# A change to a kernel

A Trainium2 kernel in raw Bass. Each change is traced through the code before it is run; then its result is given, and at the end why.

## The inputs

From the reference program:

~~~python
D_MODEL = 1024
BATCH = 1
SEQ = 256
DEPTH = 1
A_HEADS = 8
A_HEAD_DIM = 64
A_WIDTH = A_HEADS * A_HEAD_DIM
MOBA_BLOCK = 256
MOBA_TOPK = 3
MOBA_Q_CHUNK = 32
REL_BUCKETS = 32
REL_MAX_DIST = 128
B_HEADS = 8
B_HEAD_DIM = 64
B_WIDTH = B_HEADS * B_HEAD_DIM
DECAY_LORA = 64
AAA_LORA = 64
GATE_LORA = 160
GN_EPS = 64e-5
COL_A = 3 * A_WIDTH
COL_B = 3 * B_WIDTH + DECAY_LORA + AAA_LORA + GATE_LORA
COL_G = 2 * D_MODEL
TOTAL_IN = COL_A + COL_B + COL_G
PEER_HEADS = 8
PEER_NKEYS = 128
PEER_EXPERTS = PEER_NKEYS * PEER_NKEYS
PEER_TOPK = 16
PEER_QDIM = 256
PEER_HALF = PEER_QDIM // 2
PEER_CHUNK = 128
RMS_EPS = 1e-6
NEG = -1e30
kernel_name = 'moba_rwkv7_peer_hybrid'
_drawn_inputs = setup_inputs
def setup_inputs(seed: int = 0) -> dict:
    key = jax.random.key(seed)
    ks = jax.random.split(key, 26)
    f32 = jnp.float32
    L = DEPTH
    def nrm(k, shape, scale):
        return jax.random.normal(k, shape, f32) * scale
    ratio = jnp.arange(B_WIDTH, dtype=f32) / (B_WIDTH - 1)
    return {
        'x': nrm(ks[0], (BATCH, SEQ, D_MODEL), 1.0),
        'norm1_g': 1.0 + nrm(ks[1], (L, D_MODEL), 0.02),
        'w_in': nrm(ks[2], (L, D_MODEL, TOTAL_IN), D_MODEL ** -0.5),
        'rwkv_mu': jax.random.uniform(ks[3], (L, COL_B), f32),
        'w0': (-6.5 + 5.0 * ratio ** 0.85)[None, :] + nrm(ks[4], (L, B_WIDTH), 0.1),
        'w_lora_up': nrm(ks[5], (L, DECAY_LORA, B_WIDTH), 0.1),
        'a0': nrm(ks[6], (L, B_WIDTH), 0.1),
        'a_lora_up': nrm(ks[7], (L, AAA_LORA, B_WIDTH), AAA_LORA ** -0.5),
        'g_lora_up': nrm(ks[8], (L, GATE_LORA, B_WIDTH), GATE_LORA ** -0.5),
        'k_k': 0.85 + nrm(ks[9], (L, B_WIDTH), 0.05),
        'k_a': 1.0 + nrm(ks[10], (L, B_WIDTH), 0.05),
        'r_k': nrm(ks[11], (L, B_HEADS, B_HEAD_DIM), 0.1),
        'lnx_g': 1.0 + nrm(ks[12], (L, B_WIDTH), 0.02),
        'lnx_b': nrm(ks[13], (L, B_WIDTH), 0.02),
        'w_proj_a': nrm(ks[14], (L, A_WIDTH, D_MODEL), A_WIDTH ** -0.5),
        'w_proj_b': nrm(ks[15], (L, B_WIDTH, D_MODEL), B_WIDTH ** -0.5),
        'w_out': nrm(ks[16], (L, D_MODEL, D_MODEL), D_MODEL ** -0.5),
        'norm2_g': 1.0 + nrm(ks[17], (L, D_MODEL), 0.02),
        'peer_wq': nrm(ks[18], (L, D_MODEL, PEER_HEADS * PEER_QDIM), D_MODEL ** -0.5),
        'peer_subkeys': nrm(ks[19], (L, PEER_HEADS, 2, PEER_NKEYS, PEER_HALF), PEER_HALF ** -0.5),
        'peer_u': nrm(ks[20], (L, PEER_EXPERTS, D_MODEL), D_MODEL ** -0.5),
        'peer_v': nrm(ks[21], (L, PEER_EXPERTS, D_MODEL), 0.5),
        'rel_bias': nrm(ks[22], (A_HEADS, REL_BUCKETS), 0.5),
        'normf_g': 1.0 + nrm(ks[23], (D_MODEL,), 0.02),
    }
def setup_inputs(seed=0):
    import zlib
    import numpy as np
    out = dict(_drawn_inputs(seed))
    spreads = {}
    factors = {'lnx_g': 2.976, 'lnx_b': 2.873, 'normf_g': 2.902}
    for name, (base, spread) in spreads.items():
        noise = np.random.default_rng([zlib.crc32(name.encode()), seed]).standard_normal(out[name].shape)
        drawn = base * np.exp(spread * noise) if base else spread * noise
        out[name] = jnp.asarray(drawn.astype(out[name].dtype))
    for name, factor in factors.items():
        out[name] = (out[name] * factor).astype(out[name].dtype)
    return out
~~~

## The kernel

This version passes the check below. Parts that the changes do not touch are left out, as marked.

~~~python
import math
from contextlib import ExitStack
import concourse.bass as bass
from concourse import mybir
F32 = mybir.dt.float32
F32R = mybir.dt.float32r
F16 = mybir.dt.float16
U32 = mybir.dt.uint32
ALU = mybir.AluOpType
ACT = mybir.ActivationFunctionType
AX_X = mybir.AxisListType.X
P = 128
T = 256
NT = T // P
# ... lines 15 to 17 left out
HD = 64
W = HEADS * HD
# ... lines 20 to 60 left out
LEVELS = [2, 4, 8, 16, 32, 64]
NCONST = C_LV + 64 * (len(LEVELS) - 2)
STEPS = 4 * len(LEVELS)
def block_program(nc, x_t, w_in, w_proj, w_out, w_q, u_t, u_rows, v_t, vecs, gain_row, lora_wa, lora_g, rel_bias_t, bucket_onehot,
                  consts, subkeys_t, out):
    with ExitStack() as ctx:
        def sb(name, shape, dt=F32):
            return ctx.enter_context(nc.sbuf_tensor(name, shape, dt))
        def sem(name):
            return ctx.enter_context(nc.semaphore(name))
# ... lines 71 to 114 left out
        PS = ctx.enter_context(nc.psum_tensor("PS", [P, 8, 512], F32))
        bias_dram = nc.dram_tensor("bias_rows", [HEADS, 512], F32, kind="Internal").ap()
        ident = con[:, C_ID:C_ID + P]
# ... lines 118 to 129 left out
        def area(a, n, *shape):
            v = arena[:, a:a + n]
            if len(shape) == 2:
                return v.rearrange("p (a b) -> p a b", b=shape[1])
            if len(shape) == 3:
                return v.rearrange("p (a b c) -> p a b c", b=shape[1], c=shape[2])
            return v
# ... lines 137 to 146 left out
        R0 = 8192
        ones, x_rms, x_root_sb = i1T[:, 0:P], gT[:], i2T[:]
        warm = nc.alloc_sbuf_tensor_at("warm", [P, T], F32R, offset=early_at + 12 * T)
        uh = nc.alloc_sbuf_tensor_at("uh", [P, KT, T], F32R, offset=arena_at + 4 * (R0 + 4096))
        ul = nc.alloc_sbuf_tensor_at("ul", [P, KT, T], F32R, offset=arena_at + 4 * (R0 + 6144))
        sq = area(R0 + 10240, 2048, KT, T)
        xn = area(R0 + 15360, 2048, KT, T)
# ... lines 154 to 157 left out
        vtokA = area(5120, 1024, NT, W)
        PT2 = area(7168, 1024, HEADS, P)
        PT01 = hot[:].rearrange("p a b c d -> p (a b c d)").rearrange("p (h k) -> p h k", h=HEADS)
        mixw, mixg = area(R0 + 21504, 256, 1, T), area(R0 + 21760, 512, 2, T)
        kB, vB, rB = area(R0 + 16384, 1024, CT, T), area(R0 + 17408, 1024, CT, T), area(R0 + 18432, 1024, CT, T)
        mix = [mixw[:, 0, :]] + [kB[:, c, :] for c in range(CT)] + [mixg[:, c, :] for c in range(2)]
        mix += [rB[:, c, :] for c in range(CT)] + [vB[:, c, :] for c in range(CT)]
        rowsb = area(R0 + 1024, 512)
        relb = area(R0 + 1536, 8)
        lwa = area(R0 + 22528, 512)
        lg0 = area(R0 + 23040, 512)
        lg1 = area(R0 + 23552, 512)
        bonehot = area(R0 + 24064, 512)
        def slot(n):
            return area(R0 + 1024 * n, 1024, CT, T)
        gB, bonus, bh, kh, vtok = slot(0), slot(1), slot(4), slot(5), area(R0 + 6144, 1024, NT, W)
        KR = area(R0 + 2048, 2048, CT, 2, T)
        tokk = area(R0 + 7168, 512)
        tokb = area(R0 + 7680, 512)
        lw, aB = slot(8), slot(9)
        Lz = area(R0 + 10240, CT * 257, CT, 257)
        scan_ones, mids = PS[:, 3, T:2 * T], PS[:, 3, 0:20].rearrange("p (c n) -> p c n", n=5)
        fall_0 = area(R0 + 11524, 8, CT, NT)
        kk, k2 = area(R0 + 13324, 1024, CT, T), area(R0 + 14348, 1024, CT, T)
        grow = PS[:, 4:6, :].rearrange("p b (c t) -> p (b c) t", c=2)
        fall = PS[:, 6:8, :].rearrange("p b (c n t) -> p (b c) n t", c=2, n=2)
        tmp, rk = area(R0 + 19456, 1024, CT, T), area(R0 + 20480, 1024, CT, T)
        mats = area(R0 + 8192, 8192, 16, 4, P)
        S32 = area(R0 + 16896, 512, 8, HD)
        S8, W8, WT = area(R0 + 16384, 512, 8, HD), area(R0 + 17408, 512, 8, HD), area(R0 + 18432, 512, 8, HD)
        VT = [area(R0 + 19456, 512, 8, HD), area(R0 + 20480, 512, 8, HD)]
# ... lines 189 to 194 stand in the diff
        coef = area(0, P * TD, P, TD)
        rows_at = [area(P * TD + D * n, D) for n in ROW_BLOCKS]
        staged = area(P * TD + 3 * D, 2 * P, 2, P)
        row_tokens = area(P * TD + 3 * D + 2 * P, KT * TG, KT, TG)
        repeated = [xrep[:], area(P * TD + 4 * D, D)]
# ... lines 200 to 202 left out
        S = area(22528, 4096, 2, 16, P)
# ... lines 204 to 210 left out
        result = area(16384, 2048, NT, D)
# ... lines 212 to 216 left out
            return a.rearrange("p a (j b) -> p (a j) b", b=4 * n)[:, :, n:3 * n]
        def staying(a, n):
            return a.rearrange("p a (j k n) -> p (a j) k n", k=4, n=n)[:, :, 0::3, :]
        def half_rows(d):
            return slice(HD * d, HD * d + HD)
        def half_block(a, d, crosses):
            at = HD // 2 * (d != crosses)
            return a[half_rows(d), :, at:at + HD // 2]
        def level_bank(q):
# ... lines 226 to 231 stand in the diff
            return a.rearrange("p c (n t) -> p c n t", t=P)
        def columns(a, m):
            return a[..., ::-1] if chunk_head(m)[1] else a
        def bcast4(a):
            return con[:, a:a + P].unsqueeze(1).to_broadcast([P, 4, P])
        landed = [sem(f"unit_landed{j}") for j in range(RAW)]
        more_landed = [sem(f"value_unit_landed{j}") for j in range(RAW)]
        hi_made = sem("hi_made")
        lo_dve = sem("lo_made_by_vector")
        lo_pool = sem("lo_made_by_gpsimd")
# ... lines 242 to 252 stand in the diff
        xh_made, xl_dve, xl_pool = sem("xh_made"), sem("xl_made_by_vector"), sem("xl_made_by_gpsimd")
        inv_made, root_made = sem("inverse_made"), sem("root_made")
        kk_root, gn_root, kk_ps, kk_made = sem("kk_root"), sem("gn_root"), sem("kk_sums"), sem("kk_made")
        keep_made, mix_half, gates_bulk = sem("keep_made"), sem("mix_half"), sem("gates_bulk")
# ... lines 257 to 260 left out
        vA_sb = sem("vA_sb")
# ... lines 262 to 270 left out
        flip_ps, flip_sb = sem("flip_ps"), sem("flip_sb")
        turned_made = sem("turned_keys_made")
        xt_dve, masks_ps = sem("xt_made_by_vector"), sem("inverse_masks_copied")
        kept = sem("unchanged_columns_kept")
        p1_act = sem("p1_copied_by_scalar")
        p1_ps, p1_sb, x_ps, x_sb = sem("p1_ps"), sem("p1_sb"), sem("x_ps"), sem("x_sb")
# ... lines 277 to 312 left out
        def copied(g):
            return 2 + g + 1 - len([u for u in MIX_AT + list(range(26, 30)) if u <= g])
# ... lines 315 to 331 left out
        def _(sp):
            def load(src, j):
                sp.dma_start(raw[:, j, :], src).then_inc(landed[j], 16)
# ... lines 335 to 340 left out
            for dst, src in ((bonehot[0:33], bucket_onehot), (relb[0:32, 0:8], rel_bias_t), (lwa, lora_wa),
                             (lg0, lora_g[0:P]), (lg1[0:GLORA - P], lora_g[P:GLORA])):
                sp.dma_start(dst, src).then_inc(lora_in, 16)
            sp.dma_start(con[:, C_M4:NCONST], consts[:, C_M4:NCONST]).then_inc(mask_in, 16)
            for g in range(RAW, U_PROJ):
                sp.wait_ge(unit_done, g - 3)
# ... lines 347 to 353 left out
                if 0 <= q < 4:
                    h0, qt = 4 * (q // 2), q % 2
                    src = bass.AP(bias_dram.tensor, 512 * h0 + T - P - qt * P, [[1, P], [512, 4], [1, P + P * qt]])
                    sp.dma_start(Sb[:, h0:h0 + 4, P * qt:P * qt + P + P * qt], src).then_inc(bias_in, 16)
            for g in range(U_PROJ, U_OUT):
                sp.wait_ge(unit_done, g - 3)
                load(w_proj[g - U_PROJ], g % 4)
            for g in range(U_OUT, U_Q):
                sp.wait_ge(unit_done, g - 3)
                load(w_out[g - U_OUT], g % 4)
            for g in range(U_Q, U_U):
                sp.wait_ge(unit_done, g - 3)
# ... lines 366 to 369 left out
            def load_expert(i, j):
                sp.wait_ge(unit_done, 4 * i + (U_U + j - 3))
                load(u_t[4 * i + j], (U_U + j) % 4)
            copies = [(n, times, q) for n, times in enumerate(REPEATS) for q in range(times)]
# ... lines 374 to 384 left out
            for m, copy in enumerate(copies):
                load_expert(2 + m // 4, m % 4)
                if copy[2]:
                    rows_repeated(*copy)
# ... lines 389 to 393 left out
            for m, copy in enumerate(copies):
                load_expert(SPREAD_AT + m // 4, m % 4)
                picks_spread(*copy)
# ... lines 397 to 401 left out
            for j in range(RAW):
                sp.wait_ge(unit_done, U_V + j - 3)
# ... lines 404 to 408 left out
            with sp.Fori(1, NKEYS // 8) as i:
                for j in range(2 * RAW):
                    sp.wait_ge(unit_done, 8 * i + (U_V + j - 7))
                    load_value(8 * i + j, j)
            for tile in range(NT):
# ... lines 414 to 417 left out
        def _(pe):
# ... lines 419 to 446 left out
            def spread_rms(bank):
                pe.wait_ge(root_made, 1)
                for t in range(NT):
                    last = mm(PS[:, bank, P * t:P * t + P], rms[:, t:t + 1].to_broadcast([P, P]), ident, start=True,
                              stop=True)
                last.then_inc(rms_ps, 1)
            def low_part_made(n):
                def wait(k):
                    if n == 0:
                        pe.wait_ge(xl_dve, k + 1)
                    elif k < XL_POOL:
# ... lines 458 to 461 left out
            pe.sem_inc(act_evac, 2)
            pe.sem_inc(hot_ps, 2)
            pe.wait_ge(ones_made, 2)
            for _ in range(16):
                mm(PS[:, 3, 0:224], warm[:, 0:P], warm[:, 0:224], start=True, stop=True)
            for q in range(4):
                pe.wait_ge(sq_dve, q + 1)
                for k in (2 * q, 2 * q + 1):
                    last = mm(PS[:, 7, 0:T], ones, sq[:, k, :], start=(k == 0), stop=(k == KT - 1))
            last.then_inc(ss_ps, 1)
            def low_last(g):
# ... lines 473 to 486 left out
                last.then_inc(unit_done, 1)
# ... lines 488 to 502 left out
            def in_unit(g, tile_ready=None):
# ... lines 504 to 507 left out
                elif before and before[-1] in MIX_AT:
                    pe.wait_ge(mix_made, MIX_AT.index(before[-1]) + 1)
                elif before:
                    pe.wait_ge(act_evac, copied(before[-1]))
                if g == GATE_AT[0]:
                    pe.wait_ge(mid_made, 1)
                if g in WIDE:
                    wide_product(unit_bank(g), g % 4, xb, g + 1 - LO_FIRST).then_inc(unit_done, 1)
                elif g < PLAIN_UNITS:
                    low_weights_last(g, uh, ul).then_inc(unit_done, 1)
                else:
                    low_weights_last(g, xh, xl, tile_ready).then_inc(unit_done, 1)
# ... lines 520 to 538 left out
            def head_sums(banks, src, done):
                for c in range(CT):
                    last = mm(PS[:, banks[c // 2], T * (c % 2):T * (c % 2) + T], blk, src[:, c, :], start=True,
# ... lines 542 to 565 left out
            pe.wait_ge(act_evac, copied(GATE_AT[2]))
            for bank, src, n in ((6, vB, 0), (7, vB, 1), (2, kh, 0), (3, bh, 0)):
                for c in range(CT):
                    o, tokens = PS[:, bank, P * c:P * c + P], src[:, c, P * n:P * n + P]
                    last = mm(o, tokens, centred, start=True, stop=True) if bank > 3 else nc.tensor.transpose(o, tokens, ident)
                last.then_inc(tok_ps, 1)
            pe.wait_ge(bon_made, 1)
            for k in range(0, 16, 2):
# ... lines 574 to 577 left out
                for half, src in ((0, kh), (T, bh)):
                    for m in (MAT_ORDER[k], MAT_ORDER[k + 1]):
                        n, b, c = chunk_head(m)
                        t = slice(P * n, P * n + P)
                        mm(PS[:, 4 + (k + b // HD) % 4, half:half + T], src[b:b + HD, c, t],
# ... lines 583 to 586 left out
            def value_unit(g):
                splits_ready(g, lo_pool, g + 1 - LO_FIRST)
                for k in (2 * (g - 26), 2 * (g - 26) + 1):
                    c = slice(W * (k % 2), W * (k % 2) + W)
                    for n in range(NT):
# ... lines 592 to 595 left out
                last.then_inc(unit_done, 1)
# ... lines 597 to 600 left out
            for h in range(HEADS):
                b, c = HD * (h % 2), h // 2
                bank = S_BANKS[h % 4]
                if h == 3:
                    pe.wait_ge(xt_dve, 1)
                if h >= 4:
                    pe.wait_ge(sc_sb, h - 3)
# ... lines 608 to 614 stand in the diff
                    for d in range(2):
                        yield m, half_rows(d), 1 - d if s >= STEPS - 4 else d
            def level_out(s, m, d):
                return PS[half_rows(d), 4 + s % 4, HD * (m % 2):HD * (m % 2) + HD]
# ... lines 619 to 624 stand in the diff
                                  stop=True)
# ... lines 626 to 635 stand in the diff
                    pe.wait_ge(p1_sb, s + 1)
                else:
                    pe.wait_ge(p1_act, s + 1 - (STEPS - 8))
                for m, rows, side in level_blocks(s):
                    last = mm(level_out(s, m, side), P1[rows, m, :], VT[s // 4 % 2][rows, m, :], start=True, stop=True)
                last.then_inc(x_ps, 1)
            def right_sides(n, *cs):
                for c in cs:
                    for b in (0, HD):
                        m, value = 8 * n + c + b // 16, vtok[:, n, P * c + b:P * c + b + HD]
                        for d in range(2):
                            o = PS[half_rows(d), 2 + b // HD, HD * c:HD * c + HD]
                            last = mm(o, mats[:, m, 0, half_rows(d)], value, start=(c == 0), stop=(n == 0), skip_group_check=True)
                for c in cs if n else ():
                    for b in (0, HD):
                        keys = turned[HD:P, c, :] if b else KR[0:HD, c, 0, P:T]
                        for d in range(2):
                            o = PS[half_rows(d), 2 + b // HD, HD * c:HD * c + HD]
# ... lines 654 to 660 stand in the diff
                if s >= 1:
                    first_product(s - 1)
                if s >= 2:
                    second_product(s - 2)
            pe.wait_ge(vA_sb, 2)
            right_sides(0, 0, 1)
            first_product(STEPS - 1)
            second_product(STEPS - 2)
            right_sides(0, 2, 3).then_inc(g_ps, 1)
            second_product(STEPS - 1)
            def p_turned(*heads):
                pe.wait_ge(vA_sb, 2)
                for h in heads:
# ... lines 674 to 676 left out
                    for n in range(3):
                        last = nc.tensor.transpose(PS[:, 6 + h % 2, P * n:P * n + P], Sb[:, h, P * n:P * n + P], ident)
                    last.then_inc(pt_ps, 1)
            for n in range(NT):
                if n:
                    pe.wait_ge(st_sb, 2)
                    pe.wait_ge(turned_made, 1)
                if n:
                    right_sides(n, *range(CT)).then_inc(g_ps, 1)
                units(31 + 3 * n)
                if n:
                    p_turned(4, 5)
                pe.wait_ge(g_sb, n + 1)
                pe.wait_ge(x_sb, STEPS)
                for c in range(CT):
                    for h in range(2):
                        right = slice(W // 2 * h + HD * c, W // 2 * h + HD * c + HD)
                        mm(PS[half_rows(h), 4, right], WT[half_rows(h), 4 * n + c, :], Gs[half_rows(h), right], start=True, stop=True)
                for c in range(CT):
                    for h in range(2):
                        right = slice(W // 2 * h + HD * c, W // 2 * h + HD * c + HD)
                        last = mm(PS[half_rows(1 - h), 4, right], (VT[1] if h else VA)[:, 4 * n + c, :], Gs[:, right], start=True,
# ... lines 699 to 716 left out
            for c in range(CT):
                for n in range(NT):
                    heads = [(c + b // 16, b, PS[b:b + HD, 6 + c // 2, T * (c % 2) + P * n:T * (c % 2) + P * n + P])
                             for b in (0, HD)]
                    for h, b, o in heads:
                        m = 8 * n + h
                        mm(o, vtok[:, n, P * c + b:P * c + b + HD], columns(mats[:, m, 1, :], m), start=(c % 2 == n == 0),
                           stop=False, skip_group_check=True)
                    for h, b, o in heads:
                        m = 8 * n + h
                        last = mm(o, nSK[:, n, HD * h:HD * h + HD], columns(mats[:, m, 3, :], m), start=False, stop=(n == 0),
# ... lines 728 to 735 left out
            for h in range(HEADS):
                b, c = HD * (h % 2), h // 2
                o = PS[b:b + HD, 2 + c // 2, T * (c % 2):T * (c % 2) + T]
                mm(o, vtokA[:, 0, HD * h:HD * h + HD], PT01[:, h, :], start=True, stop=False)
                last = mm(o[:, P:T], vtokA[:, 1, HD * h:HD * h + HD], PT2[:, h, :], start=False, stop=True)
# ... lines 741 to 748 left out
            for g in range(U_PROJ, U_OUT):
                k = g - U_PROJ
                splits_ready(g, lo_pool, g + 1 - LO_FIRST)
                if k == 2:
                    pe.wait_ge(act_evac, 2 + evacs)
# ... lines 754 to 756 left out
                product(PS[:, PROJ_BANKS[k % 4], T:2 * T], g % 4, oh, ol, 4, 8).then_inc(unit_done, 1)
            for g in range(U_OUT, U_Q):
# ... lines 759 to 764 left out
                product(PS[:, OUT_BANKS[k % 4], 0:T], g % 4, xh, xl,
                        tile_ready=(lambda k: pe.wait_ge(y_made, k + 1)) if k == 0 else None).then_inc(unit_done, 1)
            def query_unit(i, j, tile_ready=None, first=False):
# ... lines 768 to 776 left out
                elif first:
# ... lines 778 to 786 left out
                last.then_inc(unit_done, 1)
            pe.wait_ge(act_evac, ACT_IN + 2)
# ... lines 789 to 794 left out
            for t in range(NT):
# ... lines 796 to 819 left out
            def expert_unit(i, j, tile_ready=None):
# ... lines 821 to 831 left out
                last.then_inc(unit_done, 1)
            def gathered_rows():
                pe.wait_ge(row_tokens_made, 1)
                for k in range(KT):
                    o = PS[0:TG, 2 + k // 4, P * (k % 4):P * (k % 4) + P]
                    last = nc.tensor.transpose(o, row_tokens[:, k, :], ident)
# ... lines 838 to 857 left out
            with pe.Fori(1, PICKS_AT + 1) as i:
                for j in range(4):
                    pe.wait_ge(act_evac, 4 * i + (evacs + 2 + j - 3))
                    expert_unit(i, j)
            pe.wait_ge(picks_made, 1)
            for b, src in ((2, i1s), (3, i2s), (6, bvs)):
                for n in range(NT):
                    last = nc.tensor.transpose(PS[:, b, P * n:P * n + P], src[:, n, :], ident)
                last.then_inc(picks_ps, 1)
            with pe.Fori(PICKS_AT + 1, FIRST // 4) as i:
                for j in range(4):
                    pe.wait_ge(act_evac, 4 * i + (evacs + 2 + j - 3))
                    expert_unit(i, j)
            pe.wait_ge(picks_sb, 3)
            for j in range(4):
                pe.wait_ge(act_evac, evacs + 2 + FIRST + j - 3)
# ... lines 874 to 897 left out
            def whole_unit(i, j):
# ... lines 899 to 904 left out
                last.then_inc(unit_done, 1)
# ... lines 906 to 915 left out
            low_value(0, KT - 1, u=0).then_inc(unit_done, 1)
# ... lines 917 to 922 left out
            last.then_inc(unit_done, 1)
# ... lines 924 to 931 left out
            def turned_out(c):
                pe.wait_ge(tail_made, max(c, 1 if c < 4 else 3) + 1)
                for n in range(NT):
                    last = nc.tensor.transpose(PS[:, OUT_AT[c // 4][n], P * (c % 4):P * (c % 4) + P],
                                               xT[:, c, P * n:P * n + P], ident)
                last.then_inc(fin_ps, 1)
            for c in range(KT):
# ... lines 939 to 948 left out
                for n, columns_of in enumerate(COLUMNS):
# ... lines 950 to 957 left out
        def _(act):
            def make_hi(G, j):
                act.wait_ge(landed[j], 16 * G + 16)
                nc.scalar.copy(hi[:, j, :], raw[:, j, :]).then_inc(hi_made, 1)
# ... lines 962 to 966 left out
            def operand_high(n, k0=0, k1=KT):
                for k in range(k0, k1):
                    act.wait_ge(scaled, KT * n + (k if n else k | 1) + 1)
                    tokens = slice(0, TD) if n else slice(0, T)
                    nc.scalar.copy(joined[:, k, tokens], normed(n, k)[:, tokens]).then_inc(xh_made, 1)
            nc.scalar.dma_start(vec[:, 0:NVEC], vecs).then_inc(vec_in, 16)
            nc.scalar.dma_start(xT[:, 2:4, :], x_t[:, 2:4, :]).then_inc(x_in[1], 16)
            nc.scalar.preload_act_table(ACT.Sqrt)
            act.wait_ge(vec_in, 16)
# ... lines 976 to 981 left out
            act.wait_ge(ss_ps, 1)
# ... lines 983 to 987 left out
            nc.scalar.copy(PS[:, 7, 0:T], x_rms).then_inc(x_inv_made, 1)
            def finished(g):
# ... lines 990 to 994 left out
                else:
                    act.wait_ge(unit_done, g + 1)
# ... lines 997 to 1001 left out
            def evac(*gs):
                for g in gs:
                    c = (g - U_QKV) % CT
                    if g < U_QKV + CT:
                        nc.scalar.copy(query_reversed(qA[:, c, :]), finished(g).rearrange("p (n t) -> p n t", t=P)
                                       ).then_inc(act_evac, 1)
                    else:
                        nc.scalar.copy(kA[:, c, :], finished(g)).then_inc(act_evac, 1)
            def gate_evac(*gs):
                for g in gs:
                    nc.scalar.activation(gate(GATE_AT.index(g)), finished(g), ACT.Sigmoid).then_inc(act_evac, 1)
            def gate_copy(*gs):
                for g in gs:
                    nc.scalar.copy(gate(GATE_AT.index(g)), finished(g)).then_inc(act_evac, 1)
# ... lines 1016 to 1026 left out
            nc.scalar.copy(rowsb[0:HEADS, :], PS[0:HEADS, 3, :]).then_inc(rows_sb, 1)
# ... lines 1028 to 1050 left out
            for b in range(2):
                act.wait_ge(g_lor_ps, b + 1)
                nc.scalar.copy(gB[:, 2 * b:2 * b + 2, :].rearrange("p a b -> p (a b)"), PS[:, 4 + b, :]).then_inc(lor_g, 1)
            mix_evac(9)
            gate_copy(10)
# ... lines 1056 to 1060 left out
            def growing(*cs):
                for c in cs:
                    for n in range(NT):
# ... lines 1064 to 1070 left out
            gate_copy(12)
            mix_evac(11)
            def falling(*cs):
                for c in cs:
                    for n in range(NT):
# ... lines 1076 to 1080 left out
            gate_copy(14)
# ... lines 1082 to 1086 left out
            for n, dst in enumerate((vtok[:, 0, :], vtok[:, 1, :], tokk, tokb)):
                act.wait_ge(tok_ps, n + 1)
                nc.scalar.copy(dst, PS[:, (6, 7, 2, 3)[n], :]).then_inc(tok_sb, 1)
            evac(*range(22, 26))
            act.wait_ge(mat_sb, 16)
# ... lines 1092 to 1119 stand in the diff
            def normalise(*heads):
                act.wait_ge(sum_inv, 1)
                for h in heads:
                    for n, a, b in ((0, 0, P), (1, P, P + T)):
                        nc.scalar.activation(Sb[:, h, a:b], Sb[:, h, a:b], ACT.Copy,
                                             scale=small[:, 16 + 8 * n + h:17 + 8 * n + h]).then_inc(p_made, 1)
            def p_columns(*heads):
                for h in heads:
                    act.wait_ge(pt_ps, h + 1)
                    nc.scalar.copy(PT01[:, h, :], PS[:, 6 + h % 2, 0:T]).then_inc(pt_sb, 1)
                    nc.scalar.copy(PT2[:, h, :], PS[:, 6 + h % 2, T:T + P]).then_inc(pt_sb, 1)
# ... lines 1131 to 1143 left out
            act.wait_ge(act_evac, copied(30))
# ... lines 1145 to 1157 left out
            def output_high(b):
                act.wait_ge(on_made, b + 1)
                nc.scalar.copy(oh[:, 4 + 2 * b:6 + 2 * b, :].rearrange("p a b -> p (a b)"), PS[:, 6 + b, :]
                               ).then_inc(oh_made, 1)
            gate_copy(37, 38, 39)
            output_high(0)
            output_high(1)
            gate_copy(40, 41, 42)
            hi_ahead(U_PROJ, 0, 0)
            act.wait_ge(act_evac, copied(42))
            nc.scalar.activation(late_gates, late_gates, ACT.Sigmoid).then_inc(gates_bulk, 1)
            for g in range(U_PROJ, U_OUT):
# ... lines 1170 to 1173 left out
                nc.scalar.copy(xh[:, k, :], PS[:, PROJ_BANKS[k % 4], 0:T]).then_inc(yh_made, 1)
            for g in range(U_OUT, U_Q):
# ... lines 1176 to 1180 left out
                nc.scalar.copy(xT[:, k, :], h).then_inc(h_kept, 1)
            def query_evac(i, j, cast=True):
                if cast:
                    hi_ahead(U_Q, i, j)
                act.wait_ge(unit_done, 4 * i + (U_Q + j + 1))
                nc.scalar.copy(qT[:, 4 * i + j, :], PS[:, j, T:2 * T]).then_inc(act_evac, 1)
# ... lines 1187 to 1196 left out
            nc.scalar.copy(row_tokens, xn[:, :, TD:T]).then_inc(row_tokens_made, 1)
# ... lines 1198 to 1207 left out
            def right_copy(i, j):
                act.wait_ge(unit_done, 4 * i + (U_U + j + 1))
                nc.scalar.copy(coef[:, 4 * i + j, :], PS[:, U_BANKS[j], TD:2 * TD]).then_inc(right_u, 1)
            def first_half_gelu(i, j):
                act.wait_ge(halves_u, 4 * i + (j + 1))
                nc.scalar.activation(area(0, P * TD)[:, bass.ds(4 * TD * i + TD * j, TD)], PS[:, U_BANKS[j % 4], 0:TD],
                                     ACT.Gelu).then_inc(act_evac, 1)
# ... lines 1215 to 1219 left out
            for b in range(2):
                act.wait_ge(xrep_ps, b + 1)
                for rows, columns_of in zip(repeated, COLUMNS):
                    nc.scalar.copy(rows[0:columns_of.stop - columns_of.start, 512 * b:512 * b + 512],
# ... lines 1224 to 1256 left out
            def value_hi(i, j):
                arrival, before = value_landing(j % 8)
                act.wait_ge(arrival, 16 * (i + j // 8) + 16 * before + 16)
                nc.scalar.copy(hi[:, (U_V + j) % 4, :], value_raw(j % 8)).then_inc(hi_made, 1)
            def second_right_copy(i, j, last=False):
# ... lines 1262 to 1265 left out
                act.wait_ge(unit_done, 4 * i + (U_U + FIRST + j + 1))
                nc.scalar.copy(right2[:, j % 2, :], PS[:, U_BANKS[j], TD:2 * TD]).then_inc(right_u, 1)
            def second_half_gelu(i, j):
                act.wait_ge(halves_u, 4 * i + (FIRST + j + 1))
                h = PS[:, U_BANKS[j % 4], 0:TD]
                nc.scalar.activation(h, h, ACT.Gelu).then_inc(act_evac, 1)
# ... lines 1272 to 1284 left out
            for n in range(4 * final - 8, 4 * final):
# ... lines 1286 to 1289 left out
                if n == SECOND:
                    act.wait_ge(gates_used, SECOND + 2)
                    for u in range(2):
                        nc.scalar.copy(coef_slot(u)[:, 0:TD], coef[:, u, :]).then_inc(gh_made, 1)
            early_dots, late_dots = COLUMNS[1], COLUMNS[0]
            def make_gh(i, j):
                act.wait_ge(unit_done, 4 * i + (U_V + j - 3))
                nc.scalar.copy(coef_slot(4 + j)[:, 0:TD], coef[:, 4 * i + j, :]).then_inc(gh_made, 1)
# ... lines 1298 to 1304 left out
            act.wait_ge(unit_done, U_V)
# ... lines 1306 to 1350 left out
        def _(pool):
# ... lines 1352 to 1364 left out
            for lv, size in enumerate(LEVELS):
                for q in range(4):
                    s = 4 * lv + q
                    if lv:
                        pool.wait_ge(x_sb, s - 3)
                    else:
                        pool.wait_ge(xt_dve, 1)
# ... lines 1372 to 1374 left out
                    if size == HD:
                        nc.gpsimd.tensor_copy(VA[half_rows(1), pairs(q), :], VT[1][half_rows(1), pairs(q), :]).then_inc(kept, 1)
# ... lines 1377 to 1382 left out
            pool.wait_ge(kept, columns_kept(STEPS - 1))
# ... lines 1384 to 1388 left out
            def gather(g):
                dots, n = ROW_WORK[g]
                rows = u_rows if dots else v_t.rearrange("n p d -> (n p) d")
# ... lines 1392 to 1411 left out
        def _(dve):
# ... lines 1413 to 1425 left out
            def rms_inverse(dst, src, inv):
                link(V.tensor_scalar(dst, src, 1.0 / D, RMS_EPS, ALU.mult, ALU.add))
# ... lines 1428 to 1440 left out
            V.memset(warm[:].bitcast(F32), 1.0).then_inc(ones_made, 1)
            V.memset(ones, 1.0).then_inc(ones_made, 1)
# ... lines 1443 to 1447 left out
            def unit_halves(*gs):
                for g in gs:
# ... lines 1450 to 1454 left out
                    dve.wait_ge(act_evac, copied(g))
# ... lines 1456 to 1467 left out
            def square_x(q):
                dve.wait_ge(x_in[q], 16)
                x2 = xT[:, 2 * q:2 * q + 2, :]
                V.tensor_tensor(sq[:, 2 * q:2 * q + 2, :], x2, x2, ALU.mult).then_inc(sq_dve, 1)
# ... lines 1472 to 1485 left out
            dve.wait_ge(vec_in, 16)
            V.tensor_scalar(vec[:, V_KEEP:V_KEEP + NMIX], vec[:, V_MU:V_MU + NMIX], -1.0, 1.0, ALU.mult,
                            ALU.add).then_inc(keep_made, 1)
            def rescale(g):
                dve.wait_ge(unit_done, g + 1)
# ... lines 1491 to 1589 left out
            for k in range(16):
                dve.wait_ge(mat_ps, 4 * (k // 2) + 3 + k % 2)
                V.tensor_tensor(mats[:, MAT_ORDER[k], :, :].rearrange("p (a b) c -> p a (b c)", a=2),
# ... lines 1593 to 1597 left out
            def triangle(h):
                return mats[:, :, 2, :].rearrange("p (n h c) t -> p h n c t", n=2, h=2)[:, h]
            def mask8(k):
                return PS[:, 5, HD * k:HD * k + HD].unsqueeze(1).to_broadcast([P, 8, HD])
            for d in range(2):
                last = V.tensor_tensor(S8[half_rows(d)].rearrange("p (n c) t -> p n c t", n=2),
                                       triangle(0)[half_rows(d), :, :, half_rows(d)],
                                       triangle(1)[half_rows(d), :, :, half_rows(d)], ALU.add)
            link(last)
            dve.wait_ge(masks_ps, 1)
            link(V.tensor_tensor(S8, S8, mask8(2), ALU.add))
            V.tensor_tensor(WT, S8, mask8(0), ALU.mult)
            V.tensor_tensor(VT[0], S8, mask8(1), ALU.mult)
            V.tensor_tensor(S32, S8, mask8(3), ALU.mult).then_inc(xt_dve, 1)
# ... lines 1612 to 1615 left out
                                       in1=Sb[:, h, :], op0=ALU.mult, op1=ALU.add).then_inc(sc_sb, 1)
            dve.wait_ge(sc_sb, HEADS)
            V.tensor_reduce(small[:, 0:8], Sb[:, :, 0:P], AX_X, ALU.max, negate=True).then_inc(sc_max, 1)
            V.tensor_reduce(small[:, 8:16], Sb[:, :, P:P + T], AX_X, ALU.max, negate=True).then_inc(sc_max, 1)
            def masked(s):
# ... lines 1621 to 1627 stand in the diff
                dve.wait_ge(kept, columns_kept(s))
                w, change = WT[:, pairs(q), :], level_bank(q)
                old, new = VT[lv % 2][:, pairs(q), :], VT[(lv + 1) % 2][:, pairs(q), :]
                if size == HD:
                    V.tensor_scalar(VA[half_rows(0), pairs(q), :], change[half_rows(0)], -1.0, None, ALU.mult)
                    last = V.tensor_scalar(old[half_rows(1)], change[half_rows(1)], -1.0, None, ALU.mult)
                elif size == HD // 2:
                    for d in range(2):
                        V.tensor_tensor(half_block(w, d, 1), half_block(old, d, 1), half_block(change, d, 1), ALU.subtract)
                        last = V.tensor_tensor(half_block(new, d, 0), half_block(old, d, 0), half_block(change, d, 0),
                                               ALU.subtract)
                else:
                    V.tensor_tensor(crossing(w, size), crossing(old, size), crossing(change, size), ALU.subtract)
                    last = V.tensor_tensor(staying(new, size), staying(old, size), staying(change, size), ALU.subtract)
                last.then_inc(x_sb, 1)
            for s in range(STEPS):
                if s < STEPS - 8:
# ... lines 1645 to 1647 left out
            changed(STEPS - 1)
            dve.wait_ge(sc_exp, 16)
            V.reciprocal(small[:, 16:32], small[:, 16:32]).then_inc(sum_inv, 1)
            for n in range(NT):
# ... lines 1652 to 1659 left out
                if n == 0:
                    dve.wait_ge(st_ps, 1)
                    for h in range(2):
                        rows = slice(HD * h, HD * h + HD)
                        V.tensor_tensor(ST[rows, h], PS[rows, 5, 0:CT * HD].rearrange("p (c i) -> p c i", i=HD),
                                        small[rows, 48:52].unsqueeze(2).to_broadcast([HD, CT, HD]),
# ... lines 1666 to 1670 left out
            dve.wait_ge(x_sb, STEPS)
# ... lines 1672 to 1700 left out
            dve.wait_ge(act_evac, 2 + ACT_IN)
            dve.wait_ge(gates_bulk, 2)
            for k in range(KT):
                pa, pb = PS[:, PROJ_BANKS[k % 4], 0:T], PS[:, PROJ_BANKS[k % 4], T:2 * T]
                dve.wait_ge(unit_done, U_PROJ + k + 1)
# ... lines 1706 to 1721 left out
            for k in range(KT):
                h = PS[:, OUT_BANKS[k % 4], 0:T]
                dve.wait_ge(unit_done, U_OUT + k + 1)
# ... lines 1725 to 1732 left out
            def query_halves(i, j):
                dve.wait_ge(act_evac, 4 * i + (2 + ACT_IN + j + 1))
# ... lines 1735 to 1761 left out
            for n in range(NT):
# ... lines 1763 to 1794 left out
                for i0, rows, cols, at in PAIR_BLOCKS:
                    shape = [P, HEADS, rows, cols]
                    last = V.tensor_tensor(cand[:, :, at:at + rows * cols].rearrange("p h (a b) -> p h a b", b=cols),
                                           first_ps[:, :, i0:i0 + rows].unsqueeze(3).to_broadcast(shape),
# ... lines 1799 to 1805 left out
                for side, dst in ((0, i1s), (1, i2s)):
                    if side == 0:
# ... lines 1808 to 1820 left out
                    for half in range(2):
                        r = slice(64 * half, 64 * half + 64)
                        if n == side == half == 0:
# ... lines 1824 to 1849 left out
            for taker, n in zip(takers, GROUPS):
                V.tensor_reduce(taker, ident.rearrange("p (q t) -> p t q", t=n), AX_X, ALU.add).then_inc(taker_made, 1)
# ... lines 1852 to 1892 left out
            def gated(i, j, gates_done):
                n = 4 * i + j
                dve.wait_ge(act_evac, n + (2 + ACT_IN + 16 + FIRST + 1))
# ... lines 1896 to 1909 left out
            dve.wait_ge(act_evac, 2 + ACT_IN + 16 + FIRST)
# ... lines 1911 to 2119 left out
~~~

## The check

Each version is built for the chip and then run in the instruction-level simulator with its race detector on. The run must end, and the outputs must be finite and agree with the reference within bounds. A version can fail by a data race, a semaphore race, a deadlock, NaN or inf, wrong values, a read of memory that it has not written, or a refusal by the build. The simulator fills memory that was never written with NaN and refuses most reads of bytes that still belong to an earlier tile.

## Change 1, to the kernel above

~~~diff
--- before.py
+++ after.py
@@ -189,6 +189,7 @@
         P1, VA = area(R0 + 21504, 512, 8, HD), area(R0 + 22016, 512, 8, HD)
         Gs = area(R0 + 22528, 512)
         nSK = area(R0 + 23040, 1024, 2, 512)
+        moved = area(R0 + 23040, 1024, 2, 2 * 4, HD)
         ST = area(R0 + 24064, 512, 2, CT, HD)
         turned = area(R0 + 4096, 512, CT, P)
         rstd, osq = area(R0 + 17408, 1024, CT, T), area(R0 + 18432, 1024, CT, T)
@@ -226,6 +227,9 @@
             return PS[:, 4 + q, 0:P].rearrange("p (a b) -> p a b", b=HD)
         def columns_kept(s):
             return s + 1 + (s - 15 if 16 <= s < 20 else 4 if s >= 20 else 0)
+        def p1_banks(s):
+            q, other = s % 4, 1 if s % 2 else 3
+            return PS[:, other:5 + q:4 + q - other, 0:HD] if s < STEPS - 4 else level_bank(q)
         def pairs(q):
             return slice(2 * q, 2 * q + 2)
         def turn(a):
@@ -242,11 +246,11 @@
         unit_done = sem("unit_multiplied")
         act_evac = sem("act_evacuated")
         dve_step = sem("dve_step")
-        act_step = sem("act_step")
+        sides_ps, sides_sb = sem("left_factors_moved"), sem("left_factors_kept")
         const_in, mask_in = sem("const_in"), sem("mask_in")
         x_in = [sem(f"x_in{q}") for q in range(4)]
-        vec_in, ones_made, sq_act, sq_dve, ss_ps = (sem("vec_in"), sem("ones_made"), sem("x_squared_by_scalar"),
-                                                    sem("x_squared_by_vector"), sem("x_square_sums"))
+        vec_in, ones_made, sq_dve, ss_ps = (sem("vec_in"), sem("ones_made"), sem("x_squared_by_vector"),
+                                            sem("x_square_sums"))
         uh_made, ul_made, x_root, unit_scaled = sem("uh_made"), sem("ul_made"), sem("x_root"), sem("unit_scaled")
         x_inv_made, x_rms_made = sem("x_inverse_made"), sem("x_rms_kept")
         sq_made, ss_made, rms_ps, scaled = sem("sq_made"), sem("ss_made"), sem("rms_spread"), sem("scaled")
@@ -608,7 +612,13 @@
                 mm(PS[:, bank, 0:P], qA[b:b + HD, c, 0:P], kA[b:b + HD, c, 0:P], start=True, stop=True)
                 mm(PS[:, bank, P:P + T], qA[b:b + HD, c, P:T], kA[b:b + HD, c, :], start=True,
                    stop=True).then_inc(sc_ps, 1)
+            for b, src in enumerate((S8, S32)):
+                for d, e in ((0, 0), (1, 1), (0, 1), (1, 0)):
+                    last = mm(PS[half_rows(e), d, 4 * HD * b:4 * HD * b + 4 * HD], ident[half_rows(d), half_rows(d)],
+                              src[half_rows(d), e::2, :], start=True, stop=True)
+                last.then_inc(sides_ps, 1)
             value_unit(29)
+            pe.wait_ge(sides_sb, 2)
             units(30)
             def level_blocks(s):
                 for m in (2 * (s % 4), 2 * (s % 4) + 1):
@@ -619,6 +629,10 @@
             def flip(s):
                 if s >= 4:
                     pe.wait_ge(x_sb, s - 3)
+                if s < STEPS - 4:
+                    nc.tensor.transpose(PS[:, 4 + s % 4, 0:P], WT[:, pairs(s % 4), :].rearrange("p a b -> p (a b)"), ident
+                                        ).then_inc(flip_ps, 1)
+                    return
                 for m in (2 * (s % 4), 2 * (s % 4) + 1):
                     for d in range(2):
                         last = mm(level_out(s, m, d), WT[half_rows(d), m, :], ident[half_rows(d), half_rows(d)], start=True,
@@ -626,10 +640,15 @@
                 last.then_inc(flip_ps, 1)
             def first_product(s):
                 pe.wait_ge(flip_sb, s + 1)
-                for m, rows, side in level_blocks(s):
-                    across = mats[rows, 8 * (m // 4) + 4 * (1 - side) + m % 4, 2, half_rows(side)]
-                    inputs = across if s >= STEPS - 4 else (S32 if s >= STEPS - 8 else S8)[rows, m, :]
-                    last = mm(level_out(s, m, side), inputs, W8[rows, m, :], start=True, stop=True)
+                if s < STEPS - 4:
+                    q, sides = s % 4, moved[:, 1 if s >= STEPS - 8 else 0]
+                    for e, d in ((0, 0), (1, 1), (0, 1), (1, 0)):
+                        last = mm(p1_banks(s)[half_rows(d), e, :], sides[half_rows(e), 4 * d + q, :], W8[half_rows(e), 2 * q + d, :],
+                                  start=True, stop=True)
+                else:
+                    for m, rows, side in level_blocks(s):
+                        across = mats[rows, 8 * (m // 4) + 4 * (1 - side) + m % 4, 2, half_rows(side)]
+                        last = mm(level_out(s, m, side), across, W8[rows, m, :], start=True, stop=True)
                 last.then_inc(p1_ps, 1)
             def second_product(s):
                 if s < STEPS - 8:
@@ -654,7 +673,7 @@
                             last = mm(o, keys[:, half_rows(d)], ST[b:b + HD, b // HD, c, :], start=False, stop=True,
                                       skip_group_check=True)
                 return last
-            pe.wait_ge(xt_dve, 1)
+            pe.wait_ge(vA_sb, 2)
             pe.wait_ge(sc_sb, HEADS)
             for s in range(STEPS):
                 flip(s)
@@ -1092,28 +1111,34 @@
             nc.scalar.copy(PS[:, 5, 0:4 * HD], con[:, C_NM1:C_NM1 + 4 * HD]).then_inc(masks_ps, 1)
             for g in range(26, 31):
                 hi_ahead(g, 0, 0)
-            act.wait_ge(unit_done, 30)
-            for n in range(NT):
-                nc.scalar.copy(vtokA[:, n, :], PS[:, 2 + n, :]).then_inc(vA_sb, 1)
+            for b in range(2):
+                act.wait_ge(sides_ps, b + 1)
+                nc.scalar.copy(moved[:, b].rearrange("p (d j) t -> p d (j t)", d=2), PS[:, 0:2, 4 * HD * b:4 * HD * b + 4 * HD]
+                               ).then_inc(sides_sb, 1)
             def exponential(h, n):
                 act.wait_ge(sc_max, n + 1)
                 a, b = (0, P) if n == 0 else (P, P + T)
                 nc.scalar.activation(Sb[:, h, a:b], Sb[:, h, a:b], ACT.Exp, bias=small[:, 8 * n + h:8 * n + h + 1],
                                      accum_out=small[:, 16 + 8 * n + h:17 + 8 * n + h]).then_inc(sc_exp, 1)
+            for h in range(2):
+                exponential(h, 0)
+            act.wait_ge(unit_done, 30)
+            for n in range(NT):
+                nc.scalar.copy(vtokA[:, n, :], PS[:, 2 + n, :]).then_inc(vA_sb, 1)
             def first_copied(s):
                 act.wait_ge(p1_ps, s + 1)
-                nc.scalar.copy(P1[:, pairs(s % 4), :], level_bank(s % 4)).then_inc(p1_act, 1)
-            for h in range(4):
+                nc.scalar.copy(P1[:, pairs(s % 4), :], p1_banks(s)).then_inc(p1_act, 1)
+            for h in range(2, 5):
                 exponential(h, 0)
             for s in range(STEPS):
                 act.wait_ge(flip_ps, s + 1)
                 nc.scalar.copy(W8[:, pairs(s % 4), :], level_bank(s % 4)).then_inc(flip_sb, 1)
                 if s > STEPS - 8:
                     first_copied(s - 1)
-                elif 1 <= s < 5:
-                    exponential(s + 3, 0)
-                elif 5 <= s < 13:
-                    exponential(s - 5, 1)
+                elif s % 2:
+                    exponential(s // 2, 1)
+                elif s in (2, 6, 10):
+                    exponential(5 + s // 4, 0)
                 elif s == 14:
                     gate_copy(30)
             first_copied(STEPS - 1)
@@ -1621,7 +1646,7 @@
                 lv, q = s // 4, s % 4
                 dve.wait_ge(p1_ps, s + 1)
                 across = con[:, C_LV + HD * lv:C_LV + HD * lv + HD].unsqueeze(1).to_broadcast([P, 2, HD])
-                V.tensor_tensor(P1[:, pairs(q), :], level_bank(q), across, ALU.mult).then_inc(p1_sb, 1)
+                V.tensor_tensor(P1[:, pairs(q), :], p1_banks(s), across, ALU.mult).then_inc(p1_sb, 1)
             def changed(s):
                 lv, q, size = s // 4, s % 4, LEVELS[s // 4]
                 dve.wait_ge(x_ps, s + 1)
~~~

### Trace

1. The hunks in order.
- `moved`: a view of arena words R0+23040..24063, [P, 2, 8, 64], the same words as `nSK`.
- `p1_banks(s)`: for s < 20, bank 1 or 3 together with bank 4+q.
- Semaphores: `act_step` and `sq_act` go; `sides_ps` and `sides_sb` come.
- PE after the scores: eight matmuls from S8 and S32 into banks 0 and 1, then a `sides_sb` wait before unit 30.
- `flip`: one transpose per step for s < 20.
- `first_product`: reads `moved` and W8, writes `p1_banks`.
- PE waits `vA_sb` in place of `xt_dve` before the levels.
- ACT: copies banks 0:2 into `moved`, reorders exponentials, and reads `p1_banks` in `first_copied`.
- DVE: `masked` reads `p1_banks`.

2. Shapes. `area(R0+23040, 1024, 2, 8, HD)` gives 2·8·64 = 1024 words. `other:5+q:4+q-other` gives 3:5:1 → 3,4; 1:6:4 → 1,5; 3:7:3 → 3,6; 1:8:6 → 1,7. Each has two banks. `e::2` over 8 gives 4 blocks, so each sides matmul moves 4·64 = 256 columns into 256 fp32, inside one bank. The ACT copy is [P, 2, 256] on both sides. Fp32 PSUM reads by ACT and DVE are legal, and `masked` has only one PSUM input.

3. Does the new algebra give the old P1? The transpose of WT[:, 2q:2q+2] puts WT[64d+r, 2q+e, t] at partition 64e+t, column 64d+r. After `W8[:, pairs(..)]` it is W8[half e, 2q+d, r]. The product takes `W8[half_rows(e), 2q+d]` against `sides[half_rows(e), 4d+q]`. The sides matmul puts `src[half_rows(d), e::2]` on half e, bank d, with j equal to q; the copy folds (d, j) into 4d+j. That is S8[half d, 2q+e], the old left factor. The output goes to half d, index e, hence P1[half d, 2q+e]. It matches the old placement. For s = 16..19 `moved[:, 1]` is S32, as before; s ≥ 20 keeps the old form with `level_bank`.

4. Are S8, S32 and WT ready for PE? `if h == 3: pe.wait_ge(xt_dve, 1)` precedes the sides on PE, and `xt_dve` is on the S32 product, the last of that DVE sequence. Dropping the later `xt_dve` wait loses nothing.

5. Row tiles. The Trainium skill's PSUM page says writes from different row tiles must not meet in one bank and quadrant. Sides: row tile d goes only to bank d. First product: row tile e goes only to bank index e, thus e = 0 to bank 1 or 3 and e = 1 to bank 4+q. Consecutive sides passes keep the same row tile per bank. This closes.

6. Reuse of banks 1 and 3. `first_product(k)` is issued in loop k+1; `second_product(k-2)` in loop k first waits for P1 of k-2 (`p1_sb`, or `p1_act` for s ≥ 16). So k = 2 writes bank 3 only after `masked(0)`; k = 9 writes bank 1 after `masked(7)`; k = 18 after `first_copied(16)`. Banks 2 and 3 were read by the vtokA copies, and `pe.wait_ge(vA_sb, 2)` now precedes the levels. `right_sides(0, 0, 1)` writes banks 2 and 3 after the loop, in which `second_product(18)` waited for the bank 3 reader. Within bank 4+q the old chain stands: flip, `flip_sb`, product, P1 copy, second product, `x_sb`.

7. Could PE write banks 0 and 1 for b = 1 while ACT reads them for b = 0? PE has no wait between the two passes, while ACT waits `sides_ps` at 1 and reads columns 0:256 of both banks. By that same page, disjoint columns do not excuse this. What precedes it on ACT is `hi_ahead(26)` to `hi_ahead(30)`, whose body is left out. If the call for 30 casts unit 33, three ahead in four slots, its raw data arrives only after `sp.wait_ge(unit_done, g - 3)`, i.e. 30: unit 29 is done. `value_unit(29)` follows all eight sides matmuls on PE, and matmuls complete in order, so the read would come after the b = 1 writes. A shorter lookahead would leave the pair unordered. `query_evac` calls `hi_ahead` just before waiting for its own unit, which fits three ahead. The printed lines favour an order without proving it.

8. Who else uses banks 0 and 1? Unit 30 comes after `pe.wait_ge(sides_sb, 2)`, so it cannot overwrite the sides before the copy. Its bank is left out; were it bank 1, `first_product(1)` would destroy it before `gate_copy(30)` at s = 14. S_BANKS is also left out; the h == 3 wait on the mask readers of bank 5 and the `sc_sb` wait before banks 4..7 suggest the upper banks. Units 22..25 were evacuated into kA, which the scores read, before the sides. No printed line shows a clash.

9. `moved` against other tenants. lg0 and lg1 occupied these words, but their products end before `lor_g`, far earlier. `nSK` feeds the output stage after the solve. The last `moved` read is `first_product(19)`, and the solve then waits `x_sb` STEPS. The DVE write of `nSK` is left out, but its source depends on the finished inverse. PE reads `moved` only after `sides_sb` 2.

10. Deadlock? PE issues scores, sides and `value_unit(29)` without waiting for sides_sb, so ACT's casts and copies can proceed. ACT then waits `sc_max` 1, which DVE raises after eight scores, all issued before the sides. PE next waits `vA_sb` 2, after unit 29 and two exponentials. No wait in this path leads back to itself.

11. Counts. Exponentials with n = 0: 0,1 then 2,3,4, then 5,6,7 at s = 2,6,10. With n = 1: s = 1,3,..,15 give 0..7. In all 16, as `sc_exp` needs. `gate_copy(30)` remains at 14. `first_copied` covers 16..23, eight in all. `flip_ps` rises once per step: the transpose path increments before its return, the other path at its end. The removed semaphore names appear in no printed line.

12. Weighing. Data placement, bank rotation, row tiles and counts all close. The riskiest new access is ACT's read of banks 0:2 at `sides_ps` 1 beside PE's second pass; it closes through unit 29's completion before `hi_ahead(30)` if the lookahead is three. The bank of unit 30 is the lesser doubt. No certain fault is found, so a pass is forecast, with a bank conflict as the main alternative.

Verdict before the run: it passes the check (chance of passing: 68 in 100).

### Result

The version failed with a data race.

~~~text
PsumBankConflict: PSUM bank conflict (core 0): Activation READ(PS) and the earlier PE WRITE(PS) both use PSUM bank 0, partitions 0-31, and nothing orders them: the earlier instruction is PE instruction #714 and engine Activation is only synchronized with PE instructions through #713.
Prior Instruction I-1411 :  PE Matmult out=[dt.float32@PS_set+256:[[4096, 64], [1, 256]]] in=[dt.float32@arena_set+25088:[[32768, 64], [128, 4], [1, 64]], dt.float32@con_set:[[1792, 64], [1, 64]]] start_tensor_calc=True stop_tensor_calc=True tile_size=(64, 64) tile_position=(0, 0) 
Current Instruction I-4588 : ACT TensorCopy wait:S[left_factors_moved]>=1 out=[dt.float32@arena_set+31232:[[32768, 128], [1, 512]]] in=[dt.float32@PS_set:[[4096, 128], [512, 2], [1, 256]]]  update:S[left_factors_kept]++1
~~~

## Trying a fix

Step 7 found this pair and left its order on an assumed lookahead. PE #714 reads arena 25088 = R0+16896, S32: it is the b = 1 matmul writing bank 0 from column 256. ACT I-4588 waits `left_factors_moved` at 1, covering PE through #713. The repair must make ACT wait for both passes.

~~~diff
--- before.py
+++ after.py
@@ -1113,5 +1113,5 @@
                 hi_ahead(g, 0, 0)
             for b in range(2):
-                act.wait_ge(sides_ps, b + 1)
+                act.wait_ge(sides_ps, 2)
                 nc.scalar.copy(moved[:, b].rearrange("p (d j) t -> p d (j t)", d=2), PS[:, 0:2, 4 * HD * b:4 * HD * b + 4 * HD]
                                ).then_inc(sides_sb, 1)
~~~

Count 2 comes from the last of the eight sides matmuls, so both ACT copies follow every write of the two passes. Unit 30 still waits `sides_sb` 2, so PE cannot return to these banks early. PE issues both passes without needing either copy, which leaves no cycle, and no count changes. The remaining risk is a second conflict that this one hid, likely over the left-out bank of unit 30 or `S_BANKS`. Chance of passing: 77 in 100.

The patched version passed the check.

The pass confirms that ordering both copies after the second pass removes the conflict, and no bank clash for unit 30 was reported; the patched version was not run on a chip. It cures the fault, giving up only the first copy's start beside that pass. "The repair must make ACT wait for both passes" is too strong: a PE wait on `sides_sb` 1 before the `b = 1` matmuls would also order the pair.

## Why change 1 failed

The Trainium skill's PSUM page has the rule: guard PSUM by bank and quadrant, not by address. Before the change the products read S8 and S32 straight from SBUF, so these PSUM passes did not exist.

The result on a chip could be wrong if the accesses overlap (not run). By that page the hardware does not arbitrate; it raises `PSUM_COLLISION`, and a colliding read mostly returns wrong data.

The trace in hindsight. Step 7 asked exactly the right question and named the rule, then left it open: "The printed lines favour an order without proving it." It leaned on `hi_ahead(30)` casting three units ahead, so that a landing wait would imply unit 29 done. The run refutes any such order.

Two printed facts pointed the other way. The only wait tied to this copy is `act.wait_ge(sides_ps, b + 1)`. The code before the change already had `act.wait_ge(unit_done, 30)` directly after the same `hi_ahead` loop, which would be redundant if the loop implied it.

Step 12 then turned the assumption into a closing line, "it closes through unit 29's completion", though conditionally. Step 5 is right, but covers only PE writes against PE writes. The doubt in step 8 over unit 30's bank was not the fault: the patched version leaves that unit alone and passes. The counts in step 11 hold.

To carry over. When a loop fills one PSUM bank in several passes and signals after each, check that each reader released by a signal before the last is ordered either before or after every later PE write to that bank and quadrant. Disjoint columns and an assumed side effect of another wait do not order it.
